# A change to a kernel

A Trainium2 kernel in raw Bass. Each change is traced through the code before it is run; then its result is given, and at the end why.

## The inputs

From the reference program:

~~~python
D_MODEL = 1024
BATCH = 1
SEQ = 256
DEPTH = 2
N_A_LAYERS = DEPTH // 2
N_B_LAYERS = DEPTH - N_A_LAYERS
PLE_DIM = 256
D_FF = 2816
EPS = 1e-6
N_SUBNORMS = 8
MLSTM_HEADS = 4
MLSTM_DV = D_MODEL // MLSTM_HEADS
MLSTM_DK = MLSTM_DV // 2
MLSTM_CHUNK = 128
MLSTM_QK_W = MLSTM_HEADS * MLSTM_DK
MLSTM_IN = 2 * MLSTM_QK_W + 2 * D_MODEL + 2 * MLSTM_HEADS
DIFF_HEAD_DIM = 64
DIFF_HEADS = D_MODEL // (2 * DIFF_HEAD_DIM)
Q_BLOCK = 128
DEPTH_2 = 1
D_CONV = D_MODEL
CONV_WIDTH = 3
N_HEADS = 16
HEAD_DIM = 64
D_ATTN = N_HEADS * HEAD_DIM
ATTN_PATTERNS = ((128, 1), (512, 4), (2048, 16))
QB = 128
IN_COLS = 4 * D_CONV + 4 * D_ATTN + 2 * D_MODEL
_drawn_inputs = setup_inputs
def setup_inputs(seed=0):
    out = dict(first_inputs(seed))
    for name, value in second_inputs(seed + 1).items():
        if name != "x":
            out[name + "_2"] = value
    return out
def setup_inputs(seed=0):
    import zlib
    import numpy as np
    out = dict(_drawn_inputs(seed))
    spreads = {}
    factors = {'norm_g_2': 8.0, 'b_merge_2': 42.401, 'final_g_2': 7.35, 'w_out_attn_2': 3.569}
    for name, (base, spread) in spreads.items():
        noise = np.random.default_rng([zlib.crc32(name.encode()), seed]).standard_normal(out[name].shape)
        drawn = base * np.exp(spread * noise) if base else spread * noise
        out[name] = jnp.asarray(drawn.astype(out[name].dtype))
    for name, factor in factors.items():
        out[name] = (out[name] * factor).astype(out[name].dtype)
    return out
~~~

## The kernel

This version passes the check below. Parts that the changes do not touch are left out, as marked.

~~~python
import math
from contextlib import ExitStack
import numpy as np
import concourse.bass as bass
from concourse import mybir
F32 = mybir.dt.float32
F32R = mybir.dt.float32r
BF16 = mybir.dt.bfloat16
I32 = mybir.dt.int32
ALU = mybir.AluOpType
ACT = mybir.ActivationFunctionType
AX = mybir.AxisListType.X
P = 128
TILES = 2
D = 1024
# ... lines 16 to 27 left out
PART = 512
# ... lines 29 to 32 left out
MH, MDK, MDV = 4, 128, 256
# ... lines 34 to 40 left out
S = {}
_at = 0
for _k, _v in _N.items():
    S[_k] = _at
    _at += _v
TOTAL = _at
T = {k: i for i, k in enumerate(("F0", "MI", "MO", "F1", "P0", "KV", "F2", "DQ", "DO", "F3", "P1",
                                 "HI", "HC", "HA", "HO"))}
PRE = dict(F0=0, MI=1, F1=2, P0=3, KV=4, F2=4, DQ=5, F3=6, P1=7, HI=8)
POST = dict(F0=0, MO=1, F1=2, P0=3, F2=4, DO=5, F3=6, P1=7)
FINAL_SUM = 17
FFN_NO = dict(F0=0, F1=1, F2=2, F3=3)
GAIN = dict(F0=0, MI=16, F1=32, P0=48, F2=64, DQ=80, F3=96, P1=112, KV=128, HI=136)
# ... lines 54 to 63 left out
def sum_no(j, t):
    if j == 2 * POST["F2"] + 1 and t:
# ... lines 66 to 69 left out
class At:
    def __init__(self, s, turn=None):
        self.s, self.turn = s, turn
        self.raw, self.spl = s % NRAW, s % NSPL
    def plus(self, n):
        return At(self.s + n, self.turn)
    def count(self, n=0):
        return self.s + 1 + n if self.turn is None else self.turn * NSPL + (self.s + 1 + n)
    def raw_count(self):
# ... lines 79 to 85 stand in the diff
    ctx = ExitStack()
    with ctx:
        def sb(name, shape, dt=F32):
            return ctx.enter_context(nc.sbuf_tensor(name, shape, dt))
        def sem(name):
            return ctx.enter_context(nc.semaphore(name))
# ... lines 92 to 104 left out
        ident = sb("ident", [P, P])
# ... lines 106 to 109 left out
        gcol = sb("gcol", [P, 168])
# ... lines 111 to 124 left out
        def area(at, *shape):
            n = int(np.prod(shape))
            assert at + n <= ARENA, (at, shape)
            v = arena[:, at:at + n]
            if len(shape) == 2:
                v = v.rearrange("p (a b) -> p a b", a=shape[0])
            if len(shape) == 3:
                v = v.rearrange("p (a b c) -> p a b c", a=shape[0], b=shape[1])
            return v
# ... lines 134 to 138 left out
        row_part = area(7680, 2, TILES * P)
        gate_sb = area(3072, TILES, D)
        p_nat = area(5120, TILES, 256)
# ... lines 142 to 147 stand in the diff
        sc_ = area(6144, 2, 512)
        dif = area(7680, 2, 256)
        difT = area(8448, 2, 256)
# ... lines 151 to 199 left out
        acc = ctx.enter_context(nc.psum_tensor("acc", [P, TILES, D], F32))
        gu = ctx.enter_context(nc.psum_tensor("gu", [P, TILES, 512], F32))
# ... lines 202 to 210 left out
        tile0_used = sem("tile0_used")
        slot_used = sem("slot_used")
        t_in_psum = sem("t_in_psum")
        t_scaled = sem("t_scaled")
        t_hi_ready = sem("t_hi_ready")
        t_lo_ready = sem("t_lo_ready")
        sums_ready = sem("sums_ready")
        rstd_ready = sem("rstd_ready")
        x_ready = sem("x_ready")
# ... lines 220 to 243 left out
        pt_lo_ready = sem("pt_lo_ready")
# ... lines 245 to 247 left out
        out_half_ready = sem("out_half_ready")
        out_landed = sem("out_landed")
        f_sums = sem("f_sums")
# ... lines 251 to 258 stand in the diff
            return 4 * n + 2 * t + half + 1
        def tok(t):
            return slice(t * P, (t + 1) * P)
        def t_bank(q, t, half):
            if q == "DO" and t:
                return (tb, gu)[half][:, 1, :]
            if q in ("KV", "HI", "HA", "HO", "DO") or (q in ("P0", "P1", "DQ") and t):
                return acc[:, t, 512 * half:512 * half + 512]
            return tb[:, half, :]
# ... lines 268 to 359 left out
        def _(sp):
            def small_loads():
                sp.dma_start(rows2[0:8], A["kv_norm"].rearrange("(k c) -> k c", c=P)).then_inc(rows2_landed, 16)
                sp.dma_start(rows2[8:16], A["norm_g_2"][0].rearrange("(k c) -> k c", c=P)
                             ).then_inc(rows2_landed, 16)
                sp.dma_start(rows2[16:40], A["conv_w_2"][0].rearrange("w (k c) -> (w k) c", c=P)
                             ).then_inc(rows2_landed, 16)
                sp.dma_start(p_nat, A["p"][0, 0].rearrange("(t p) c -> p t c", p=P)).then_inc(p_landed, 16)
                sp.dma_start(bg_bc[:], A["mlstm_b_gates"].broadcast_to([P, 8])).then_inc(wg_landed, 16)
                sp.dma_start(wg_raw[:], A["mlstm_w_in"][0].rearrange("(k p) c -> p k c", p=P)[:, :, 3072:3080]
                             ).then_inc(wg_landed, 16)
            def load(slot, halves):
                if slot.turn is None and slot.s == 1:
                    sp.wait_ge(x_landed[0], 16)
                    sp.dma_start(x[:, 1, :], A["x"][0, tok(1), :]).then_inc(x_landed[1], 16)
                if slot.turn is None and slot.s == 2:
                    sp.wait_ge(raw_landed[0], 32)
                if slot.turn is None and slot.s == NRAW:
                    small_loads()
                if slot.turn is None and slot.s == NRAW + 1:
                    sp.dma_start(gain_bc, A["norm_g"][0, 1].rearrange("(o d) -> o d", o=1).broadcast_to([P, D])
                                 ).then_inc(gain_landed, 16)
                if slot.turn is not None or slot.s >= NRAW:
# ... lines 383 to 389 stand in the diff
                    dst = w_raw[:, slot.raw, :].rearrange("p (k u c) -> p k u c", k=4, u=2)
                    load(slot, [(dst[:, :, u, :], up_src[:, 4 * half:4 * half + 4, bass.ds(n * CH + u * FF, CH)])
                                for u in range(2)])
                def down(n, slot):
                    dst = w_raw[:, slot.raw, :].rearrange("p (f c) -> p f c", f=2)
                    load(slot, [(dst[:, f:f + 1, :], down_src[:, bass.ds(n * 2 + f, 1), :]) for f in range(2)])
                s0 = S[name]
                up(0, At(s0), 0)
# ... lines 398 to 403 stand in the diff
                        a = At(s0 + 5 + 3 * d, i)
                        up(i * 2 + (2 + d), a, 0)
                        up(i * 2 + (2 + d), a.plus(1), 1)
                        down(i * 2 + (1 + d), a.plus(2))
                a = At(s0 + FFN_SLOTS - 4)
                up(NIT - 1, a, 0)
# ... lines 410 to 416 stand in the diff
                    order = [(c, j) for j in range(2) for c in cols]
                for i, (col, j) in enumerate(order):
                    slot = At(s0 + i)
# ... lines 420 to 425 stand in the diff
                src = w_proj.rearrange("(f p) c -> p f c", p=P)
                load(slot, [(dst[:, f, :], src[:, f, :]) for f in range(2)])
                linear(S[name] + 1, w_gate, (0, 512))
            both = (0, 512)
            ffn("F0", A["w_ffn_in"][0, 0], A["w_ffn_out"][0, 0])
            linear(S["MI"], A["mlstm_w_in"][0], [512 * c for c in range(6)])
# ... lines 432 to 439 stand in the diff
            ple("P1", A["w_ple_proj"][1], A["w_ple_gate"][1])
            linear(S["HI"], A["w_in_2"][0], [512 * c for c in H_ORDER])
            linear(S["HC"], A["w_out_conv_2"][0], both)
            linear(S["HA"], A["w_out_attn_2"][0], both)
            linear(S["HO"], A["w_o_2"][0], both)
            for t in range(TILES):
                sp.wait_ge(out_ready, t + 1)
                sp.dma_start(out[0, tok(t), 0:512], f_out[:, t, 0:512]).then_inc(out_landed, 16)
                sp.wait_ge(out_half_ready, t + 1)
                sp.dma_start(out[0, tok(t), 512:1024], f_out[:, t, 512:1024]).then_inc(out_landed, 16)
            sp.wait_ge(out_landed, 32 * TILES)
        @block.gpsimd
        def _(pool):
# ... lines 453 to 455 left out
            pool.memset(ident[:], 0.0).then_inc(ident_ready, 1)
# ... lines 457 to 472 left out
            def subtract(slot):
                pool.wait_ge(hi_ready, slot.count())
                for part in range(SLOT // PART):
                    cols = slice(PART * part, PART * part + PART)
# ... lines 477 to 492 left out
        def _(act):
# ... lines 494 to 498 left out
            def round_hi(slot):
                act.wait_ge(raw_landed[slot.raw], slot.raw_count())
                if slot.turn is not None or slot.s >= NSPL:
                    act.wait_ge(slot_used, slot.count(-NSPL))
                nc.scalar.copy(w_hi[:, slot.spl, :], w_raw[:, slot.raw, :]).then_inc(hi_ready, 1)
            def ahead(slot):
                if slot.turn is not None or slot.s + AHEAD < TOTAL:
                    round_hi(slot.plus(AHEAD))
            def load_gain(row):
                act.dma_start(gain_bc, row.rearrange("(o d) -> o d", o=1).broadcast_to([P, D])
                              ).then_inc(gain_landed, 16)
            def sum_of(j, t, src):
                if sum_no(j, t):
                    act.wait_ge(sums_ready, sum_no(j, t))
                nc.scalar.activation(squares[:], src, ACT.Square,
                                     accum_out=ssq[:, 2 * j + t:2 * j + t + 1]).then_inc(sums_ready, 1)
            def pre_sum(name, t):
# ... lines 516 to 518 left out
                else:
                    act.wait_ge(x_ready, x_count(m - 1, t, 1))
                sum_of(2 * m, t, x[:, t, :])
            def t_hi(q, t, halves=(0, 1)):
                for half in halves:
# ... lines 524 to 529 stand in the diff
                        continue
                    act.wait_ge(t_in_psum, psum_units(u))
                    if q == "DO":
                        nc.scalar.activation(hi, b, ACT.Copy, scale=subln).then_inc(t_hi_ready, 1)
                    elif q in T_FACTOR:
                        nc.scalar.activation(hi, b, ACT.Copy, scale=T_FACTOR[q]).then_inc(t_hi_ready, 1)
                    else:
                        nc.scalar.copy(hi, b).then_inc(t_hi_ready, 1)
# ... lines 538 to 555 left out
            def acc_sum(name, last_slot):
                def post_sum(t):
                    act.wait_ge((tile0_used, slot_used)[t], last_slot + 1)
# ... lines 559 to 562 left out
            def ffn(name, following):
# ... lines 564 to 567 left out
                def iteration(n, a, has_down):
                    b = a.plus(1)
                    def silu(t):
                        act.wait_ge((tile0_used, slot_used)[t], b.count())
# ... lines 572 to 585 left out
                    if n < NIT - 1:
                        silu(1)
                        if n == 0 and name == "F0":
# ... lines 589 to 591 left out
                            nc.scalar.copy(wg_hi[:], wg_raw[:]).then_inc(wg_split, 1)
# ... lines 593 to 612 left out
                def skewed_two():
                    def silu(n, t):
                        act.wait_ge((tile0_used, slot_used)[t], s0 + 2 * n + 2)
# ... lines 616 to 621 left out
                    def turned(n):
# ... lines 623 to 643 left out
                def by_rows(n, i, a):
# ... lines 645 to 651 left out
                    for j in range(2):
                        act.wait_ge(h_ready, i * 4 + (2 * NIT * f + 2 * n + j + 1))
                        nc.scalar.copy(h_rows(n)[0][:, j, :], up_rows(j)[:, 0:2 * P]).then_inc(row_hi_ready, 1)
# ... lines 655 to 658 left out
            def p_hi(layer):
                act.wait_ge(pt_in_psum, layer + 1)
                nc.scalar.copy(pT_hi[:], (acc[:, 1, 0:512], tb[:, 1, :])[layer].rearrange("p (k c) -> p k c", k=2)
                               ).then_inc(pt_hi_ready, 1)
            def ple(name, layer, following):
                m, s0 = PRE[name], S[name]
                ahead(At(s0 + 1))
                def gate(t):
                    act.wait_ge(rstd_ready, 2 * m + t + 1)
                    for c in range(2):
                        act.wait_ge((tile0_used, slot_used)[t], s0 + 1 + 2 * c + 2)
# ... lines 670 to 687 left out
            def mlstm():
# ... lines 689 to 722 left out
                nc.scalar.copy(m_C.rearrange("p (a b) -> p a b", a=2), gu[:]).then_inc(m_state_ready, 1)
                def output_gate(c, t):
                    act.wait_ge((tile0_used, slot_used)[t], s0 + 2 * c + 2)
                    nc.scalar.activation(pair(c, t), pair(c, t), ACT.Sigmoid,
                                         scale=rstd[:, 2 * m + t:2 * m + t + 1]).then_inc(m_o_gate, 1)
                def turned_p(t):
                    act.wait_ge(m_pt_in_psum, t + 1)
                    nc.scalar.copy(m_PT[t], tb[:, t, :]).then_inc(m_pt_ready, 1)
# ... lines 731 to 756 left out
            def diff():
                m, s0 = PRE["DQ"], S["DQ"]
                def evacuate(t, half):
                    act.wait_ge(rstd_ready, 2 * m + t + 1)
                    act.wait_ge((tile0_used, slot_used)[t], s0 + 2 * half + 2)
                    cols = slice(512 * half, 512 * half + 512)
# ... lines 763 to 781 left out
                def turned(i):
# ... lines 783 to 785 left out
                    nc.scalar.copy(difT[:, i % 2, :], tb[:, 1, 0:256]).then_inc(d_dt_ready, 1)
# ... lines 787 to 797 left out
                act.wait_ge(x_ready, x_count(4, 1, 1))
# ... lines 799 to 846 left out
            def hybrid():
# ... lines 848 to 850 left out
                def step(k):
# ... lines 852 to 861 left out
                    if 0 <= h < AH:
# ... lines 863 to 865 left out
                        nc.scalar.copy(h_pT[:, h % 2, :], tb[:, 0, 0:LCOLS]).then_inc(h_pt_ready, 1)
# ... lines 867 to 874 left out
                for c in range(20):
# ... lines 876 to 883 left out
                    if c in (10, 12, 14, 15):
                        act.wait_ge(rstd_ready, 2 * m + 2)
                        for t in range(TILES):
                            act.wait_ge((tile0_used, slot_used)[t], s0 + 2 * c + 2)
# ... lines 888 to 890 left out
                    if c == 15:
                        act.wait_ge(h_conv, 8)
                        act.dma_start(h_bm, A["b_merge_2"].broadcast_to([P, 2 * D])).then_inc(h_bm_landed, 16)
# ... lines 894 to 901 left out
                for t in range(TILES):
                    act.wait_ge((tile0_used, slot_used)[t], S["HC"])
                    act.wait_ge(h_z_ready, 4)
                    for half in range(2):
                        nc.scalar.copy(xT_hi[:, 4 * half:4 * half + 4, tok(t)],
                                       h_zT[:, 4 * half:4 * half + 4, tok(t)]).then_inc(t_hi_ready, 1)
# ... lines 908 to 926 left out
                for t in range(TILES):
                    for half in range(2):
                        cols = slice(512 * half, 512 * half + 512)
                        act.wait_ge(x_ready, x_count(8, t, half))
# ... lines 931 to 937 left out
            def first_hi(part):
                act.wait_ge(raw_landed[0], At(0).raw_count())
                cols = slice(512 * part, 512 * part + 512)
                nc.scalar.copy(w_hi[:, 0, cols], w_raw[:, 0, cols]
                               ).then_inc(first_hi_part if part < 3 else hi_ready, 1)
            act.dma_start(x[:, 0, :], A["x"][0, tok(0), :]).then_inc(x_landed[0], 16)
            act.dma_start(rows1, A["norm_g"].rearrange("l n (k c) -> (l n k) c", c=P)).then_inc(rows1_landed, 16)
# ... lines 945 to 957 left out
            ffn("F0", "MI")
            act.wait_ge(x_ready, x_count(0, 1, 1))
            load_gain(A["mlstm_head_norm"][0].rearrange("h d -> (h d)"))
            mlstm()
            act.wait_ge(x_ready, x_count(1, 1, 1))
            load_gain(A["norm_g"][0, 5])
            ffn("F1", "P0")
            act.wait_ge(x_ready, x_count(2, 1, 1))
            load_gain(A["norm_g"][0, 7])
            ple("P0", 0, "KV")
            ahead(At(S["KV"] + 2))
            ahead(At(S["KV"] + 3))
            act.wait_ge(x_ready, x_count(3, 1, 1))
            load_gain(A["norm_g"][1, 1])
            act.dma_start(p_nat, A["p"][1, 0].rearrange("(t p) c -> p t c", p=P)).then_inc(p_landed, 16)
            act.dma_start(lamv, A["diff_lambda"][0].rearrange("(o a) d -> o (a d)", o=1).broadcast_to([P, 256])
# ... lines 974 to 987 stand in the diff
            t_hi("F2", 1)
            ahead(At(S["F2"]))
            ffn("F2", "DQ")
            diff()
            act.wait_ge(x_ready, x_count(5, 1, 1))
            load_gain(A["norm_g"][1, 5])
            ffn("F3", "P1")
            act.wait_ge(x_ready, x_count(6, 1, 1))
            load_gain(A["norm_g"][1, 7])
# ... lines 997 to 999 left out
        def _(dve):
# ... lines 1001 to 1006 left out
            def rsqrt_steps(sums, mean, z, tmp, inv_n, root=None):
                link(v.tensor_scalar(mean, sums, inv_n, EPS, ALU.mult, ALU.add))
                link(v.tensor_scalar(z.bitcast(I32), mean.bitcast(I32), -0.5, MAGIC, ALU.mult, ALU.add))
                for c in (3.0, 12.0, 768.0):
# ... lines 1011 to 1013 left out
                    else:
                        link(v.tensor_tensor(tmp, z, mean, ALU.mult))
                        link(v.tensor_tensor(tmp, tmp, z, ALU.mult))
                        to = z if root is None or c < 768.0 else root
                        link(v.scalar_tensor_tensor(to, tmp, c, z, ALU.subtract, ALU.mult))
# ... lines 1019 to 1022 left out
            def gain_of(q, half):
                g = GAIN[q] + 4 * half
                return gcol[:, g:g + 4].unsqueeze(2).broadcast_to([P, 4, P])
            def t_units(q, t, halves=(0, 1), amid=None):
                def scale(u):
                    dve.wait_ge(t_in_psum, psum_units(u))
                    b = t_bank(q, t, u % 2)
                    kc = b.rearrange("p (k c) -> p k c", k=4)
                    v.tensor_tensor(kc, kc, gain_of(q, u % 2), ALU.mult).then_inc(t_scaled, 1)
                def low(u):
# ... lines 1033 to 1039 stand in the diff
                        v.scalar_tensor_tensor(xT_lo[:, to[0], to[1]], b, factor, hi, ALU.mult, ALU.subtract
                                               ).then_inc(t_lo_ready, 1)
# ... lines 1042 to 1048 stand in the diff
                    amid()
                for half in halves:
                    low(4 * T[q] + 2 * t + half)
            def pre_norm(name, t):
# ... lines 1053 to 1057 left out
            def boundary(name, gain_no, weight, last_slot, following, before=None, between=None):
                n = POST[name]
                dve.wait_ge(gain_landed, 16 * gain_no)
                for t in range(TILES):
                    if before:
                        before(t)
                    else:
                        dve.wait_ge((tile0_used, slot_used)[t], last_slot + 1)
                    norm_steps(2 * n + 1, t)
                    i = 2 * (2 * n + 1) + t
                    for half in range(2):
                        cols = slice(512 * half, 512 * half + 512)
                        if between and not t:
                            between[half]()
                        if t or n:
                            dve.wait_ge(x_ready, x_count(n - (not t), not t, half))
                        y = acc[:, t, cols]
                        link(v.scalar_tensor_tensor(y, y, zed[:, i:i + 1], gain_bc[:, cols], ALU.mult, ALU.mult))
                        v.scalar_tensor_tensor(x[:, t, cols], y, weight * ZS, x[:, t, cols],
                                               ALU.mult, ALU.add).then_inc(x_ready, 1)
# ... lines 1078 to 1080 left out
                    elif t and following in SKEWED:
                        pre_norm(following, 0)
                    elif t and following in ("KV", "HI"):
                        t_units(following, t, (0,))
                        t_units(following, t, (1,))
                    elif not t or following != "DQ":
                        t_units(following, t)
                    if not t and following == "DQ":
                        pre_norm(following, 0)
                if following not in SKEWED and following != "DQ":
                    pre_norm(following, 0)
                    pre_norm(following, 1)
# ... lines 1093 to 1098 stand in the diff
                    def step(k):
                        return i * 20 + row_count(f, n, 10, k)
                    def whole(rows, part, k):
                        high, low = rows[:, 0:2 * P], rows[:, 2 * P:4 * P]
# ... lines 1103 to 1109 left out
                    for j in range(2):
                        dve.wait_ge((tile0_used, slot_used)[j], At(s0 + 3 * n, i).count())
# ... lines 1112 to 1116 left out
                    hi, lo = h_rows(n)
# ... lines 1118 to 1189 left out
            def p_lo(layer):
                dve.wait_ge(pt_hi_ready, layer + 1)
                v.tensor_tensor(pT_lo[:], (acc[:, 1, 0:512], tb[:, 1, :])[layer].rearrange("p (k c) -> p k c", k=2),
                                pT_hi[:].bitcast(F32), ALU.subtract).then_inc(pt_lo_ready, 1)
            def ple(name, layer, gain_no, following):
                def gated(t):
                    dve.wait_ge(gate_ready, 4 * layer + 2 * t + 2)
                    v.tensor_tensor(acc[:, t, :], acc[:, t, :], gate_sb[:, t, :], ALU.mult).then_inc(hb_ready, 1)
                    dve.wait_ge(hb_ready, 2 * layer + t + 1)
                boundary(name, gain_no, 1.0, None, following, before=gated)
            def mlstm():
# ... lines 1201 to 1204 left out
                def take(c):
                    for t in range(TILES):
                        dve.wait_ge((tile0_used, slot_used)[t], s0 + 2 * c + 2)
# ... lines 1208 to 1281 left out
                v.tensor_copy(m_n, acc[:, 1, 512:516]).then_inc(m_state_ready, 1)
                dve.wait_ge(m_inter_in_psum, 1)
                dve.wait_ge(m_exped, 2)
                v.tensor_tensor(m_qn_den, acc[:, 1, 516:520], m_exp1[:, 4:8], ALU.mult).then_inc(m_qn_den_ready, 1)
# ... lines 1286 to 1302 left out
                def gate_gain(c, t):
                    dve.wait_ge(m_o_gate, 2 * (c - 4) + t + 1)
                    cols = slice(512 * (c - 4), 512 * (c - 4) + 512)
# ... lines 1306 to 1311 left out
                for t in range(TILES):
                    c = slice(4 * t, 4 * t + 4)
                    if t:
                        dve.wait_ge(t_lo_ready, 4 * T["MO"] + 2)
# ... lines 1316 to 1320 left out
                    for h in range(MH):
                        cols = slice(MDV * h, MDV * h + MDV)
# ... lines 1323 to 1331 left out
            def diff():
# ... lines 1333 to 1371 left out
                def normed(t, half):
                    c = 32 + 8 * t + 4 * half
                    cols = slice(512 * half, 512 * half + 512)
# ... lines 1375 to 1423 left out
            def hybrid():
# ... lines 1425 to 1458 left out
                def take(c):
                    for t in range(TILES):
                        dve.wait_ge((tile0_used, slot_used)[t], s0 + 2 * c + 2)
# ... lines 1462 to 1493 left out
                def gate_before_sigmoid(c, t):
                    dve.wait_ge(h_bm_landed, 16)
                    dve.wait_ge((tile0_used, slot_used)[t], s0 + 2 * c + 2)
# ... lines 1497 to 1521 left out
                for t in range(TILES):
                    gate_before_sigmoid(18, t)
                    gate_before_sigmoid(19, t)
                    for half in range(2):
                        dve.wait_ge(t_hi_ready, 4 * T["HC"] + 2 * t + half + 1)
                        at = (slice(4 * half, 4 * half + 4), tok(t))
                        v.tensor_tensor(xT_lo[:, at[0], at[1]], h_zT[:, at[0], at[1]],
                                        xT_hi[:, at[0], at[1]].bitcast(F32), ALU.subtract).then_inc(t_lo_ready, 1)
                dve.wait_ge(h_sig, 4)
                for t in range(TILES):
                    dve.wait_ge((tile0_used, slot_used)[t], S["HC"] + 4)
                    for half, src in enumerate((gu, tb)):
                        cols = slice(512 * half, 512 * half + 512)
# ... lines 1535 to 1537 left out
                for t in range(TILES):
                    dve.wait_ge(h_sig, 4 + t + 1)
                    dve.wait_ge((tile0_used, slot_used)[t], S["HA"] + 4)
# ... lines 1541 to 1544 left out
                for t in range(TILES):
                    z, tmp, mean, part = (f_stat[:, 4 * t + i:4 * t + i + 1] for i in range(4))
                    for half, src in enumerate((gu, tb)):
                        cols = slice(512 * half, 512 * half + 512)
                        dve.wait_ge((tile0_used, slot_used)[t], S["HO"] + 2 * half + 2)
                        v.tensor_tensor(x[:, t, cols], src[:, t, :], x[:, t, cols], ALU.add
                                        ).then_inc(x_ready, 1)
                        dve.wait_ge(x_ready, x_count(8, t, half))
# ... lines 1553 to 1582 left out
            def late_rows():
                dve.wait_ge(gcol_in_psum, 2)
                v.tensor_copy(gcol[:, P:168], acc[:, 0, 512:552]).then_inc(gcol_ready, 1)
                dve.wait_ge(gcol_ready, 2)
                p_lo(0)
            def first_lo():
                for part in range(4):
                    cols = slice(512 * part, 512 * part + 512)
# ... lines 1591 to 1605 left out
            v.tensor_copy(gcol[:, 0:P], acc[:, 0, 0:P]).then_inc(gcol_ready, 1)
# ... lines 1607 to 1610 left out
            pre_norm("F0", 0)
            third_lo()
            ffn("F0", 1, "MI")
# ... lines 1614 to 1623 stand in the diff
                        i = 2 * PRE["KV"] + t
                        v.tensor_scalar(dst[:, t, 512 * (c % 2):512 * (c % 2) + 512], pair(c, t),
                                        rstd[:, i:i + 1], None, ALU.mult).then_inc(kv_copied, 1)
                    if g:
                        t_units("F2", t)
# ... lines 1629 to 1635 left out
            ffn("F2", 6, "DQ")
            diff()
            ffn("F3", 8, "P1")
# ... lines 1639 to 1641 left out
        def _(pe):
            mm = nc.tensor.matmul
            def has_t(q, t, half):
                pe.wait_ge(t_lo_ready, 4 * T[q] + 2 * t + half + 1)
            def has_t_hi(q, t, half):
                pe.wait_ge(t_hi_ready, 4 * T[q] + 2 * t + half + 1)
            def first_across_tile(s, out):
                def hi(k):
# ... lines 1650 to 1668 left out
                last.then_inc(tile0_used, 1)
            def across_tile(slot, half, t, out, q=None):
# ... lines 1671 to 1690 left out
                last.then_inc((tile0_used, slot_used)[t], 1)
# ... lines 1692 to 1702 left out
            def down_tile(slot, a_hi, a_lo, t, first, final, amid=None, low=None):
# ... lines 1704 to 1721 left out
                last.then_inc((tile0_used, slot_used)[t], 1)
            def t_units(q, t, src, wait, halves=(0, 1)):
                for half in halves:
                    u = 4 * T[q] + 2 * t + half
                    wait(half)
                    if u >= 2:
                        pe.wait_ge(t_lo_ready, u - 1)
# ... lines 1729 to 1731 left out
            def t_of_x(name, t, halves=(0, 1)):
                n = PRE[name]
                def wait(half):
                    if n:
                        pe.wait_ge(x_ready, x_count(n - 1, t, half))
                    elif half == 0:
                        pe.wait_ge(x_landed[t], 16)
                t_units(name, t, lambda k: x[:, t, tok(k)], wait, halves)
            def ffn(name, following):
                f, s0 = FFN_NO[name], S[name]
                def gate_up_rows(n, i, a):
                    for half in range(2):
                        slot = a.plus(half)
                        pe.wait_ge(lo_ready, slot.count())
                        for part, pair_of in enumerate((gate_rows, up_rows)):
# ... lines 1747 to 1762 left out
                            for j in range(2):
                                if part == 1:
                                    done[j].then_inc((tile0_used, slot_used)[j], 1)
                                elif half == 1:
                                    done[j].then_inc(gate_in_psum, 1)
                def down_n(n, turn, slot):
                    pe.wait_ge(ht_lo_ready, ht_count(f, n) if turn is None else turn * 2 + ht_count(f, n))
                    hi, lo = h_rows(n) if n else (hT_hi, hT_lo)
                    for t in range(TILES):
                        down_tile(slot, hi, lo, t, n == 0, False)
                def turn_rstd():
                    c = 2 * PRE[name]
                    pe.wait_ge(rstd_ready, c + 2)
                    for t in range(TILES):
                        ins = nc.tensor.transpose(tb[:, 1, tok(t)], rstd[:, c + t:c + t + 1].broadcast_to([P, P]),
                                                  ident[:])
                    ins.then_inc(rs_row_in_psum, 1)
                def turn_h(n, source=hs):
# ... lines 1781 to 1784 left out
                    for k in range(2):
                        for t in range(TILES):
                            ins = nc.tensor.transpose(tb[:, 0, 256 * k + P * t:256 * k + P * t + P],
                                                      source[:, t, tok(k)], ident[:])
                    ins.then_inc(ht_in_psum, 1)
                def second_tile():
# ... lines 1791 to 1800 stand in the diff
                    across_tile(At(0), 0, 1, gu[:, 1, :], name)
                    first_across_tile(1, gu[:, 0, :])
                    second_tile()
                    across_tile(At(1), 1, 1, gu[:, 1, :], name)
                elif name in SKEWED:
# ... lines 1806 to 1808 left out
                    t_of_x(name, 1)
# ... lines 1810 to 1825 left out
                if name == "F0":
                    pe.wait_ge(gcol_ready, 2)
                    pe.wait_ge(pt_lo_ready, 1)
# ... lines 1829 to 1867 left out
            def ple(name, layer, following):
                s0 = S[name]
                pe.wait_ge(pt_lo_ready, layer + 1)
                for t in range(TILES):
                    pe.wait_ge(x_ready, x_count(PRE[name] - 1, t, 1))
                    if t:
                        pe.wait_ge(t_lo_ready, 4 * T[name] + 4)
# ... lines 1875 to 1987 left out
            def diff():
                s0 = S["DQ"]
                def half_slot(slot, half, part, t, out, q):
# ... lines 1991 to 2000 left out
                    if part == 1:
                        last.then_inc((tile0_used, slot_used)[t], 1)
# ... lines 2003 to 2010 left out
                def turn_q(t, half):
                    pe.wait_ge(d_qn_ready, 2 * t + half + 1)
                    for k in range(4):
                        ins = nc.tensor.transpose(acc[:, t, 512 * half + P * k:512 * half + P * k + P],
                                                  qn[:, t, tok(4 * half + k)], ident[:])
# ... lines 2016 to 2021 stand in the diff
                    w = P * (t + 1)
                    for k, h in enumerate(hh):
                        for a in range(2):
                            b = slice(64 * a, 64 * a + 64)
                            ins = mm((tb, gu)[a][:, 0, w * k:w * k + w], qT[b, h, tok(t)], kT[b, h, 0:w],
                                     start=True, stop=True)
                    ins.then_inc(d_scores, 1)
                def turn(i):
# ... lines 2030 to 2032 left out
                    for k in range(2):
                        ins = nc.tensor.transpose(tb[:, 1, tok(k)], dif[:, i % 2, tok(k)], ident[:])
# ... lines 2035 to 2211 left out
                by_tile(S["HC"], 4, "HC", gu_tb, (None, lambda: t_of_a(0)))
                by_tile(S["HA"], 4, "HA", acc_outs, (lambda: t_of_a(1), lambda: t_of_m(0)))
                by_tile(S["HO"], 4, "HO", gu_tb, (lambda: t_of_m(1), None))
            def turn_gains(part):
                if part == 1:
                    pe.wait_ge(rows1_landed, 16)
                    nc.tensor.transpose(acc[:, 0, 0:P], rows1, ident[:]).then_inc(gcol_in_psum, 1)
                else:
                    pe.wait_ge(rows2_landed, 16 * 3)
                    nc.tensor.transpose(acc[:, 0, 512:552], rows2[0:40], ident[0:40, 0:40]
# ... lines 2222 to 2228 left out
            t_of_x("F0", 0)
            turn_gains(1)
            keep_warm(WARM_SECOND)
            pe.wait_ge(consts_ready, 8)
            ffn("F0", "MI")
# ... lines 2234 to 2262 stand in the diff
            ple("P1", 1, "HI")
            hybrid()
_INS = ["x", "p", "norm_g", "w_ffn_in", "w_ffn_out", "w_ple_proj", "w_ple_gate", "mlstm_w_in", "mlstm_b_gates",
        "mlstm_head_norm", "mlstm_w_out", "kv_norm", "w_kv", "diff_w_q", "diff_lambda", "diff_subln", "diff_w_out",
        "norm_g_2", "w_in_2", "b_merge_2", "conv_w_2", "w_out_conv_2", "w_out_attn_2", "w_o_2", "final_g_2"]
def kernel(**inputs):
# ... lines 2269 to 2274 left out
    for name in _INS:
        a = _np.ascontiguousarray(inputs[name])
        arrays[f"in_{name}"] = a
        aps[name] = nc.dram_tensor(f"in_{name}", a.shape, _mybir.dt.from_np(a.dtype), kind="ExternalInput").ap()
    out = nc.dram_tensor("out_x", (1, 256, 1024), F32, kind="ExternalOutput").ap()
# ... lines 2280 to 2282 left out
~~~

## The check

Each version is built for the chip and then run in the instruction-level simulator with its race detector on. The run must end, and the outputs must be finite and agree with the reference within bounds. A version can fail by a data race, a semaphore race, a deadlock, NaN or inf, wrong values, a read of memory that it has not written, or a refusal by the build. The simulator fills memory that was never written with NaN and refuses most reads of bytes that still belong to an earlier tile.

## Change 1, to the kernel above

~~~diff
--- before.py
+++ after.py
@@ -79,7 +79,7 @@
         base = 32 * (self.s // NRAW + 1)
         return base if self.turn is None else self.turn * (32 * NSPL // NRAW) + base
 def psum_units(u):
-    return u + 1 - (4 if u >= 4 * T["HC"] else 0)
+    return u + 1 - 4 * sum(u >= 4 * T[q] for q in ("F2", "HC"))
 def scaled_units(u):
     return psum_units(u) - 4 * sum(u >= 4 * T[q] for q in ("MO", "DO"))
 def program(nc, A, out):
@@ -142,6 +142,10 @@
         kT = area(11776, 8, 256)
         v_sh = area(9728, TILES, D)
         kn = area(3072, TILES, D)
+        blocks = area(5632, 4, 512)
+        xF = area(11776, 8, 256)
+        x_bounce, k_bounce = (nc.dram_tensor(f"{n}_bounce", (4, P, 512), F32, kind="Internal").ap()
+                              for n in ("x", "k"))
         qn = area(2048, TILES, D)
         qT = area(4096, 8, 256)
         o_sq = area(1024, 2, 512)
@@ -251,8 +255,13 @@
         f_root = sem("f_root")
         f_gained = sem("f_gained")
         kv_copied = sem("kv_copied")
-        kt_in_psum = sem("kt_in_psum")
-        kt_ready = sem("kt_ready")
+        x_blocks_turned = sem("x_blocks_turned")
+        x_bounced = sem("x_bounced")
+        xf_landed = sem("xf_landed")
+        xf_scaled = sem("xf_scaled")
+        k_blocks_turned = sem("k_blocks_turned")
+        k_bounced = sem("k_bounced")
+        kt_landed = sem("kt_landed")
         def pair(c, t):
             return (gu[:, t, :], acc[:, t, 0:512], acc[:, t, 512:1024])[c % 3]
         def x_count(n, t, half):
@@ -383,7 +392,27 @@
                     sp.wait_ge(lo_ready, slot.count(-NRAW))
                 for view, src in halves:
                     sp.dma_start(view, src).then_inc(raw_landed[slot.raw], 16)
-            def ffn(name, w_in, w_out):
+            def store_blocks(bounce, stored):
+                for i in range(4):
+                    sp.dma_start(bounce[i].rearrange("(j b) n -> b j n", j=4), blocks[32 * i:32 * i + 32]
+                                 ).then_inc(stored, 16)
+            def load_turned(turned, bounce, landed):
+                for i in range(4):
+                    sp.dma_start(turned.rearrange("p k (t n) -> p (k t) n", t=2)[:, :, 32 * i:32 * i + 32],
+                                 bounce[i].rearrange("c (n a) -> c n a", a=32)).then_inc(landed, 16)
+            def turn_x():
+                sp.wait_ge(x_blocks_turned, 2)
+                store_blocks(x_bounce, x_bounced)
+                sp.wait_ge(x_bounced, 64)
+                load_turned(xF, x_bounce, xf_landed)
+            def store_keys():
+                sp.wait_ge(k_blocks_turned, 2)
+                store_blocks(k_bounce, k_bounced)
+            def load_keys():
+                sp.wait_ge(k_bounced, 64)
+                sp.wait_ge(t_lo_ready, 4 * T["F2"] + 4)
+                load_turned(kT, k_bounce, kt_landed)
+            def ffn(name, w_in, w_out, amid=None):
                 up_src = w_in.rearrange("(k p) c -> p k c", p=P)
                 down_src = w_out.rearrange("(f p) c -> p f c", p=P)
                 def up(n, slot, half):
@@ -398,6 +427,8 @@
                 up(0, At(s0 + 1), 1)
                 up(1, At(s0 + 2), 0)
                 up(1, At(s0 + 3), 1)
+                if amid:
+                    amid()
                 down(0, At(s0 + 4))
                 with sp.Fori(0, (NIT - 3) // 2) as i:
                     for d in (0, 1):
@@ -410,7 +441,7 @@
                 up(NIT - 1, a.plus(1), 1)
                 down(NIT - 2, a.plus(2))
                 down(NIT - 1, a.plus(3))
-            def linear(s0, w, cols, halves_first=False):
+            def linear(s0, w, cols, halves_first=False, after={}):
                 src = w.rearrange("(k p) c -> p k c", p=P)
                 order = [(c, j) for c in cols for j in range(2)]
                 if halves_first:
@@ -420,6 +451,8 @@
                     dst = w_raw[:, slot.raw, :].rearrange("p (k c) -> p k c", k=4)
                     load(slot, [(dst[:, 2 * k:2 * k + 2, :],
                                  src[:, 4 * j + 2 * k:4 * j + 2 * k + 2, col:col + 512]) for k in range(2)])
+                    if i in after:
+                        after[i]()
             def ple(name, w_proj, w_gate):
                 slot = At(S[name])
                 dst = w_raw[:, slot.raw, :].rearrange("p (f c) -> p f c", f=2)
@@ -432,8 +465,9 @@
             linear(S["MO"], A["mlstm_w_out"][0], both)
             ffn("F1", A["w_ffn_in"][0, 1], A["w_ffn_out"][0, 1])
             ple("P0", A["w_ple_proj"][0], A["w_ple_gate"][0])
-            linear(S["KV"], A["w_kv"], [512 * c for c in range(4)])
-            ffn("F2", A["w_ffn_in"][1, 0], A["w_ffn_out"][1, 0])
+            linear(S["KV"], A["w_kv"], [512 * c for c in range(4)], after={6: turn_x})
+            ffn("F2", A["w_ffn_in"][1, 0], A["w_ffn_out"][1, 0], amid=store_keys)
+            load_keys()
             linear(S["DQ"], A["diff_w_q"][0], both)
             linear(S["DO"], A["diff_w_out"][0], both, halves_first=True)
             ffn("F3", A["w_ffn_in"][1, 1], A["w_ffn_out"][1, 1])
@@ -524,6 +558,11 @@
                     u = 4 * T[q] + 2 * t + half
                     hi = xT_hi[:, 4 * half:4 * half + 4, tok(t)]
                     b = t_bank(q, t, half).rearrange("p (k c) -> p k c", k=4)
+                    if q == "F2":
+                        act.wait_ge((tile0_used, slot_used)[t], S["F2"])
+                        act.wait_ge(xf_scaled, half + 1)
+                        nc.scalar.copy(hi, xF[:, 4 * half:4 * half + 4, tok(t)]).then_inc(t_hi_ready, 1)
+                        continue
                     if q in GAIN:
                         act.wait_ge(t_scaled, scaled_units(u))
                         nc.scalar.copy(hi, b).then_inc(t_hi_ready, 1)
@@ -974,14 +1013,8 @@
                           ).then_inc(d_landed, 16)
             act.dma_start(subln, A["diff_subln"].rearrange("o d -> d o")).then_inc(d_landed, 16)
             ahead(At(S["KV"] + 4))
-            for w in range(4):
-                act.wait_ge(kt_in_psum, w + 1)
-                nc.scalar.copy(kT[:, 4 * (w % 2):4 * (w % 2) + 4, tok(w // 2)],
-                               acc[:, w % 2, 0:512].rearrange("p (k c) -> p k c", k=4)
-                               ).then_inc(kt_ready, 1)
-                if w == 1:
-                    ahead(At(S["KV"] + 5))
-                    p_hi(1)
+            ahead(At(S["KV"] + 5))
+            p_hi(1)
             ahead(At(S["KV"] + 6))
             t_hi("F2", 0)
             ahead(At(S["KV"] + 7))
@@ -1033,7 +1066,10 @@
                     half = u % 2
                     dve.wait_ge(t_hi_ready, u + 1)
                     to = (slice(4 * half, 4 * half + 4), tok(t))
-                    b = t_bank(q, t, half).rearrange("p (k c) -> p k c", k=4)
+                    if q == "F2":
+                        b = xF[:, 4 * half:4 * half + 4, tok(t)]
+                    else:
+                        b = t_bank(q, t, half).rearrange("p (k c) -> p k c", k=4)
                     hi = xT_hi[:, to[0], to[1]].bitcast(F32)
                     if q in T_FACTOR:
                         factor = subln if q == "DO" else T_FACTOR[q]
@@ -1042,7 +1078,7 @@
                     else:
                         v.tensor_tensor(xT_lo[:, to[0], to[1]], b, hi, ALU.subtract).then_inc(t_lo_ready, 1)
                 for half in halves:
-                    if q not in GAIN:
+                    if q not in GAIN or q == "F2":
                         break
                     scale(4 * T[q] + 2 * t + half)
                 if amid:
@@ -1093,6 +1129,8 @@
             def ffn(name, gain_no, following):
                 f, m, s0 = FFN_NO[name], PRE[name], S[name]
                 def take_row():
+                    if name == "F2":
+                        dve.wait_ge(k_bounced, 64)
                     dve.wait_ge(rs_row_in_psum, f + 1)
                     v.tensor_copy(rs_row, tb[:, 1, 0:2 * P]).then_inc(rs_row_ready, 1)
                 def by_rows(n, i):
@@ -1614,10 +1652,27 @@
             mlstm()
             ffn("F1", 4, "P0")
             ple("P0", 0, 5, "KV")
+            def turn_blocks(src, t, turned):
+                to = blocks.rearrange("p j (k t a) -> p j t k a", t=2, a=32)[:, :, t]
+                v.transpose(to.rearrange("p j k a -> p k j a"),
+                            src[:, t, :].rearrange("p (k j b) -> p k j b", j=4, b=32)).then_inc(turned, 1)
+            dve.wait_ge(x_ready, x_count(POST["P0"], 1, 1))
+            for t in range(TILES):
+                turn_blocks(x, t, x_blocks_turned)
             dve.wait_ge(rstd_ready, 2 * PRE["KV"] + 2)
             for g, dst in enumerate((kn, v_sh)):
                 if g:
+                    dve.wait_ge(kv_copied, 4)
+                    dve.wait_ge(x_bounced, 64)
+                    for t in range(TILES):
+                        turn_blocks(kn, t, k_blocks_turned)
                     p_lo(1)
+                    dve.wait_ge(xf_landed, 64)
+                    for half in range(2):
+                        xk = xF[:, 4 * half:4 * half + 4, :]
+                        g0 = GAIN["F2"] + 4 * half
+                        v.tensor_tensor(xk, xk, gcol[:, g0:g0 + 4].unsqueeze(2).broadcast_to([P, 4, 256]), ALU.mult
+                                        ).then_inc(xf_scaled, 1)
                 for t in range(TILES):
                     for c in (2 * g, 2 * g + 1):
                         dve.wait_ge((tile0_used, slot_used)[t], S["KV"] + 2 * c + 2)
@@ -1791,10 +1846,10 @@
                     if name == "F0":
                         turn_gains(2)
                         turn_p(0)
-                    elif name != "F2":
+                    elif name == "F2":
+                        pe.wait_ge(kv_copied, 8)
+                    else:
                         t_of_x(name, 1)
-                if name == "F2":
-                    t_of_x(name, 1)
                 if name == "F0":
                     first_across_tile(0, gu[:, 0, :])
                     t_of_x(name, 1)
@@ -2016,6 +2071,8 @@
                     ins.then_inc(d_pl_in_psum, 1)
                 def scores(i):
                     t, hh = d_step(i)
+                    if i == 0:
+                        pe.wait_ge(kt_landed, 64)
                     if i:
                         pe.wait_ge(d_negmax, d_maxima(i - 1))
                     pe.wait_ge(d_pl_ready, 2 * t + hh[-1] // 4 + 1)
@@ -2234,29 +2291,15 @@
             mlstm()
             ffn("F1", "P0")
             ple("P0", 0, "KV")
-            def turn_keys(t):
-                pe.wait_ge(kv_copied, 4)
-                for w in (2 * t, 2 * t + 1):
-                    if t:
-                        pe.wait_ge(kt_ready, w - 1)
-                    for k in range(4):
-                        ins = nc.tensor.transpose(acc[:, w % 2, tok(k)], kn[:, t, tok(4 * (w % 2) + k)], ident[:])
-                    ins.then_inc(kt_in_psum, 1)
-            def t_of_x_again():
-                pe.wait_ge(pt_lo_ready, 2)
-                t_of_x("F2", 0)
             by_tile(S["KV"], 4, "KV", pair, (lambda: t_of_x("KV", 1, (0,)), None), lambda: t_of_x("KV", 1, (1,)))
             pe.wait_ge(kv_copied, 3)
             for t in range(TILES):
                 for i in range(4):
                     across_tile(At(S["KV"] + 4 + i), i % 2, t, pair(2 + i // 2, t))
-                    if t == 0 and i == 1:
-                        turn_keys(0)
                     if t == 0 and i == 2:
                         turn_p(1)
-                        turn_keys(1)
-                    if t == 1 and i == 2:
-                        t_of_x_again()
+            pe.wait_ge(pt_lo_ready, 2)
+            pe.wait_ge(kv_copied, 6)
             ffn("F2", "DQ")
             diff()
             ffn("F3", "P1")
~~~

### Trace

1. Hunks in order.
 - `psum_units`: subtracts 4 for units at or after F2 as well as HC; `scaled_units` inherits it.
 - New buffers: `blocks` (arena 5632..7680), `xF` (11776..13824, the same columns as `kT`), two DRAM bounces of (4, 128, 512).
 - Semaphores: `kt_in_psum` and `kt_ready` go; seven arrive.
 - SP: `turn_x` after KV load 6, `store_keys` after F2 load 3, `load_keys` after F2's loads.
 - ACT: `t_hi` for F2 reads `xF`; the four key copies go.
 - DVE: F2's `low` reads `xF`, F2 is not scaled in PSUM, `take_row` waits `k_bounced`, `turn_blocks` transposes `x` and `kn`, and `xF` is multiplied by the gain.
 - PE: `turn_keys` and `t_of_x` for F2 go; waits on `pt_lo_ready`, `kv_copied` 6 and 8, and `kt_landed` arrive.

2. Index map. `to` is blocks `[p, j, t, k, a]` reordered to `[p, k, j, a]`, shape [128, 8, 4, 32]; the source is `p (k j b) -> p k j b`, the same shape. The Trainium skill says that the DVE transpose works on independent 32x32 blocks. In quadrant i, blocks[32i+b, j, (k t a)] = x[128t+32i+a, 128k+32j+b]. The store puts this at bounce[i][32j+b, (k t a)], [32, 4, 512] on both sides. The load writes `turned[c, (k t), 32i+a]` from bounce[i][c, n, a], [128, 16, 32] on both sides. With c = 32j+b this is feature 128k+c of token 128t+32i+a, the layout that matmul operands had before. For k=0, t=1, i=3: tokens 224..255, columns 224..255 of `xF[:, 0]`. The map is right.

3. Operand legality. Both transposes read and write SBUF fp32 with both dimensions divisible by 32. The output steps are 64 (k), 512 (j) and 1 (a), all along the partition, so no later dimension steps partitions. Whether the builder takes a three-dimensional free pattern there is not shown. The DMAs have contiguous last dimensions of 512 or 32 elements. A load has 128*16 = 2048 runs over 16 engines, far below 65,535 each. Partition slices begin at 0, 32, 64 and 96 as dim 0.

4. `x` chain. DVE waits `x_count(3, 1, 1)` = 16, hence all of P0's update. Two transposes raise `x_blocks_turned` to 2, SP's value. Four stores give `x_bounced` 64, SP waits 64, four loads give `xf_landed` 64, DVE waits 64. Several DMAs share a semaphore, but each wait asks for the total, so partial completions cannot meet it. The DRAM write to read is ordered.

5. Key chain. `kn` is written by four copies (`kv_copied` 1..4); DVE waits 4. Can the second transposition overwrite `blocks` while stores still read them? `dve.wait_ge(x_bounced, 64)` closes it. `k_blocks_turned` 2 releases the stores, and `load_keys` waits `k_bounced` 64.

6. `xF` and `kT` share bytes. F2 units are 24..27, so the last low sets `t_lo_ready` to 28. `sp.wait_ge(t_lo_ready, 4 * T["F2"] + 4)` is 28. Each low waits its `t_hi_ready`, so ACT's reads are covered too. The first reader of `kT`, `scores(0)`, waits `kt_landed` 64.

7. Counts. `t_in_psum` before DQ: F0, MI, MO, F1, P0, KV make 24; psum_units(28) = 28+1-4 = 25. Scaled units omit MO: 20 before, and 25-4 = 21. For F3 onward DO is subtracted as before. `t_hi_ready` and `t_lo_ready` still get four each from F2, so PE's `t_lo_ready, u - 1` is still met.

8. F2 split. ACT waits `tile0_used` or `slot_used` at `S["F2"]` before rewriting `xT_hi`, so KV's matmuls on that tile are over. `xf_scaled` is 1 for half 0 and 2 for half 1. DVE's `low` follows `t_hi_ready`, which also covers `xT_lo`. The gain is columns 64..71 of `gcol`, row 8 of `norm_g`, which is [1, 0]; four columns per half match k.

9. PSUM. c=0 and c=3 use `gu`, c=1 uses `acc[.., 0:512]`, c=2 uses `acc[.., 512:]`. KV's second pass writes c=2 and c=3 after `kv_copied` 3, which covers `gu` of both tiles. Before F2, `kv_copied` 6 means tile 0's c=2 and c=3 have been copied; 8 in `second_tile` covers tile 1. `pt_lo_ready` 2 covers the `tb[:, 1, :]` read by `p_hi(1)` and `p_lo(1)`. The removed `kv_copied, 4` wait protected key transposes that are gone. The inner F2 lines are partly left out.

10. Deadlock. Does SP blocking in `turn_x` starve P0? P0's own slots are loaded earlier; KV+7 is the first held back. ACT's rounding of KV+7 can wait for it only after `turn_x`, which needs P0's end; `ple` precedes `ahead(KV+2)` in ACT's stream. The value of `AHEAD` is left out. The loop turn consumes six slots and `count` uses `turn * NSPL`, so NSPL is 6, and the rounding of KV+7 needs `slot_used` only to KV+2.
 Next, `t_hi("F2", 0)` waits for KV+7 on tile 0 before `ahead(KV+7)`. The rounding of KV+7 comes from `ahead(KV+7-AHEAD)`, earlier for any AHEAD of at least 1. DVE's `p_lo(1)` waits `p_hi(1)`, after `ahead(KV+5)`; the loads that needs do not wait on `p_lo`. `store_keys` needs `k_blocks_turned`, issued before `p_lo(1)`. No cycle.

11. End of F2: SP's `load_keys` stands before DQ's loads. Its two waits are met at F2's beginning, so DQ rounding late in F2 is not stopped.

12. `blocks` neighbours. `p_nat` is 5120..5632 and `kn` ends at 5120, both disjoint. `qT` (4096..6144) and `sc_` (6144..7168) overlap, but are used in `diff`, after F2. F2's own row buffers may overlap; `take_row` waits `k_bounced` 64 before `rs_row`. Which F2 buffers are written before `take_row` is in left-out lines, as are the addresses of `hs` and `lamv`. That cannot be decided from the printed text.

13. Removed synchronisation: `kt_ready` was awaited only in `turn_keys` among printed lines, and `scores` gained its own wait. `p_hi(1)` still waits `pt_in_psum` 2, which follows P0's matmuls on PE; the Trainium skill says matmuls complete in program order, so `pT_hi` is free.

14. Weighing. No printed line yields a fault. The riskiest new access is the reload of `kT` over `xF`, closed by `sp.wait_ge(t_lo_ready, 4 * T["F2"] + 4)` and `pe.wait_ge(kt_landed, 64)`. Remaining doubts are a data race on `blocks` with an unseen F2 buffer, and a build refusal of the transpose pattern. The forecast is a pass.

Verdict before the run: it passes the check (chance of passing: 76 in 100).

### Result

The version passed the check. It also gave the right result on a Trainium2 chip.

## Why change 1 passed

A near version failed with a data race:

~~~text
PsumBankConflict: PSUM bank conflict (core 0): PE WRITE(gu) and the earlier DVE READ(gu) both use PSUM bank 4, partitions 0-31, and nothing orders them: the earlier instruction is DVE instruction #625 and engine PE is only synchronized with DVE instructions through #622.
[cut]
~~~

From that version to this one:

~~~diff
--- before.py
+++ after.py
@@ -1847,5 +1847,7 @@
                         turn_gains(2)
                         turn_p(0)
-                    elif name != "F2":
+                    elif name == "F2":
+                        pe.wait_ge(kv_copied, 8)
+                    else:
                         t_of_x(name, 1)
                 if name == "F0":
@@ -2298,4 +2300,5 @@
                         turn_p(1)
             pe.wait_ge(pt_lo_ready, 2)
+            pe.wait_ge(kv_copied, 6)
             ffn("F2", "DQ")
             diff()
~~~

The easiest place to break is the reuse of PSUM by F2. In the kernel before the change, `t_hi` for F2 waited `t_scaled`, which DVE raised in `t_units("F2", t)` after its `kv_copied` copies of tile t, so F2's high parts could not be ready before those reads ended. Now ACT's `nc.scalar.copy(hi, xF[...])` waits `xf_scaled`, which DVE raises before the copies of c=2 and c=3. `t_hi_ready` therefore no longer implies that `pair(3, t)`, which is `gu[:, t, :]`, has been read.

Two lines restore the order. `pe.wait_ge(kv_copied, 6)` covers tile 0 (copies 5 and 6), and `kv_copied, 8` in `second_tile` covers tile 1.

The near version lacks both and fails with PE writing `gu` against an unordered DVE read in bank 4: PE is synchronized with DVE through #622 and the read is #625. With `acc` in the first four banks, bank 4 is `gu[:, 0, :]`, and `pe.wait_ge(kv_copied, 3)` already orders its c=0 copy, so the read is the c=3 copy of tile 0; the first F2 matmuls' own waits are left out. The version with only one of the waits was not run.

The deciding rule is from the PSUM page: two engines must be kept apart by bank and quadrant, and the chip does not arbitrate.

The trace in hindsight. The forecast was right. Step 9 decided it: counts 6 and 8 recount correctly against the order c=2, c=3 per tile. It did not say why the waits became necessary, namely that `t_hi` for F2 moved from `t_scaled` to `xf_scaled`, and step 14 ranked the `kT` reload as riskier. Step 9 rested partly on left-out F2 lines, step 10 on the left-out value of `AHEAD`, and step 12 left F2's unseen buffers open. The pass settles, for the build and the simulator, the doubts about the transpose pattern and about a race on `blocks`; the chip run gave the right result.

To carry over. When an operand's source moves from PSUM to SBUF, list which PSUM reads its old ready semaphore ordered, and check that the next PE writer of those banks is still ordered after those reads.
